# A change to a kernel

A Trainium2 kernel in Tile for eight cores. Each change is traced through the code before it is run; then its result is given, and at the end why.

## The inputs

From the reference program:

~~~python
D_MODEL = 2048
BATCH = 1
SEQ = 256
DEPTH = 1
CHUNK = 64
Q_BLOCK = 128
ROPE_THETA = 10000.0
EPS = 1e-6
DA_HEADS = 8
DA_HEAD_DIM = 128
DA_V_DIM = 2 * DA_HEAD_DIM
DA_QK_WIDTH = DA_HEADS * 2 * DA_HEAD_DIM
DA_WIDTH = DA_HEADS * DA_V_DIM
RW_HEAD_DIM = 64
RW_HEADS = D_MODEL // RW_HEAD_DIM
RW_WIDTH = RW_HEADS * RW_HEAD_DIM
RW_DECAY_RANK = max(32, int(round(math.sqrt(D_MODEL) * 1.8 / 32)) * 32)
RW_AAA_RANK = max(32, int(round(math.sqrt(D_MODEL) * 1.8 / 32)) * 32)
RW_GATE_RANK = max(32, int(round(0.6 * D_MODEL ** 0.8 / 32)) * 32)
RW_GN_EPS = 1e-5 * RW_HEAD_DIM
RW_TOTAL = 3 * RW_WIDTH + RW_DECAY_RANK + RW_AAA_RANK + RW_GATE_RANK
D_FF = -(-8 * D_MODEL // (3 * 256)) * 256
OFF_DA_Q = 0
OFF_DA_K = OFF_DA_Q + DA_QK_WIDTH
OFF_DA_V = OFF_DA_K + DA_QK_WIDTH
OFF_RW = OFF_DA_V + DA_WIDTH
OFF_GATE = OFF_RW + RW_TOTAL
N_IN = OFF_GATE + 2 * D_MODEL
kernel_name = "hybrid_diffattn_rwkv7_gated_block"
~~~

The reference program's inputs, by name, type and shape, before any split over the cores:

~~~text
x: bfloat16 [1, 256, 2048]
w_in: bfloat16 [1, 2048, 16832]
b_gate: bfloat16 [1, 4096]
g_mix_pre: bfloat16 [1, 2048]
g_mix_post: bfloat16 [1, 2048]
g_ffn_pre: bfloat16 [1, 2048]
g_ffn_post: bfloat16 [1, 2048]
da_lambda_q: bfloat16 [1, 2, 128]
da_lambda_k: bfloat16 [1, 2, 128]
da_subln_g: bfloat16 [1, 256]
rw_mu: bfloat16 [1, 6592]
rw_w0: bfloat16 [1, 2048]
rw_w_up: bfloat16 [1, 96, 2048]
rw_a0: bfloat16 [1, 2048]
rw_a_up: bfloat16 [1, 96, 2048]
rw_g_up: bfloat16 [1, 256, 2048]
rw_k_k: bfloat16 [1, 2048]
rw_k_a: bfloat16 [1, 2048]
rw_r_k: bfloat16 [1, 32, 64]
rw_ln_w: bfloat16 [1, 2048]
rw_ln_b: bfloat16 [1, 2048]
w_branch_a: bfloat16 [1, 2048, 2048]
w_branch_b: bfloat16 [1, 2048, 2048]
w_out: bfloat16 [1, 2048, 2048]
w_ffn_in: bfloat16 [1, 2048, 11264]
w_ffn_out: bfloat16 [1, 5632, 2048]
~~~

## The kernel

This version passes the check below. Parts that the changes do not touch are left out, as marked.

~~~python
import math
import numpy as np
import ml_dtypes
import concourse.bass as bass
from concourse import mybir
from contextlib import ExitStack
ACT = mybir.ActivationFunctionType
ALU = mybir.AluOpType
AX = mybir.AxisListType
BF = mybir.dt.bfloat16
F32 = mybir.dt.float32
ALL8 = ("core_a", "core_b", "hbm")
# ... lines 13 to 22 left out
def _consts():
    i = np.arange(128)
    same = (i[:, None] // 64) == (i[None, :] // 64)
    eye = np.eye(128)
# ... lines 27 to 49 left out
def kernel(tc, ins, outs):
    nc = tc.nc
    V, S, G, PE, SY = nc.vector, nc.scalar, nc.gpsimd, nc.tensor, nc.sync
    out = outs[0]
    mm = PE.matmul
    P = 128
    with tc.sbuf_pool(name="cst", bufs=1) as cp, \
         tc.sbuf_pool(name="wts", bufs=1) as wp, \
         tc.sbuf_pool(name="act", bufs=1) as ap, \
         tc.psum_pool(name="pacc", bufs=3) as pacc, \
         tc.psum_pool(name="prw", bufs=3) as prw, \
         tc.psum_pool(name="pat", bufs=2) as pat:
        def acc_tile(name):
            return pacc.tile([P, 2, 256], F32, name=name, tag="acc")
        def rw_tile(name, shape=(P, 512), dt=F32):
            return prw.tile(list(shape), dt, name=name, tag="rw")
        def at_tile(name, shape=(P, 512), dt=F32):
            return pat.tile(list(shape), dt, name=name, tag="at")
        ph1 = ExitStack()
        ph2 = ExitStack()
        p1a = ph1.enter_context(tc.sbuf_pool(name="ph1a", bufs=1))
        p1 = ph1.enter_context(tc.sbuf_pool(name="ph1", bufs=1))
# ... lines 72 to 79 stand in the diff
        cst_d = nc.inline_tensor(data, name="cst_tab")
        cst = cp.tile([P, data.shape[1]], BF, name="cst")
        def C(n):
            o, w = offs[n]
# ... lines 84 to 101 stand in the diff
        pid = SY.partition_id()
        W = ins["w_in"][0].rearrange("(k p) c -> p k c", p=P)
        wlow = ap.tile([P, 16, 128], BF, name="wlow", tag="wl")
        SY.dma_start(out=wlow[:], in_=W[:, :, bass.ds(pid * 56 + 12288, 128)])
        def load_w_dyn(name, off, pieces=2):
            t = wtile(name)
            n = 16 // pieces
            for i in range(pieces):
                SY.dma_start(out=t[:, i * n:(i + 1) * n, :],
                             in_=W[:, i * n:(i + 1) * n, bass.ds(pid * 256 + off, 256)])
# ... lines 112 to 121 stand in the diff
        vrow(56, ins["rw_a0"][0], 2)
        vrow(58, ins["rw_k_k"][0], 2)
        vrow(60, ins["rw_k_a"][0], 2)
        vrow(62, ins["rw_r_k"][0].rearrange("h d -> (h d)"), 2)
        vrow(64, ins["rw_ln_w"][0], 2)
        vrow(66, ins["rw_ln_b"][0], 2)
        vrow(75, ins["da_subln_g"][0], 2)
        vrow(16, ins["g_mix_post"][0], 16)
        vrow(32, ins["g_ffn_pre"][0], 16)
        wr = load_w_dyn("wr", 6144)
        SY.dma_start(out=cst[:, 128:], in_=cst_d[:, 128:])
        wv = load_w_dyn("wv", 10240)
        wu, au, gu = ins["rw_w_up"][0], ins["rw_a_up"][0], ins["rw_g_up"][0]
# ... lines 135 to 149 left out
        for T in range(2):
# ... lines 151 to 164 left out
        wov = ins["w_out"][0].rearrange("(k p) c -> p k c", p=P)
        for i in range(2):
            SY.dma_start(out=wo[:, :, i * 1024:(i + 1) * 1024], in_=wov[:, :, i * 1024:(i + 1) * 1024])
        FI = ins["w_ffn_in"][0].rearrange("(k p) c -> p k c", p=P)
        wfi = []
        for i in range(2):
            pair = []
            for gu_ in range(2):
                t = wtile(f"wf{i}{gu_}")
                for h in range(2):
                    SY.dma_start(out=t[:, h * 8:h * 8 + 8, :],
                                 in_=FI[:, h * 8:h * 8 + 8, bass.ds(pid * 704 + 5632 * gu_ + i * 256, 256)])
# ... lines 177 to 197 stand in the diff
                s = cc.sems[sem_i[0]]
# ... lines 199 to 205 stand in the diff
            V.tensor_copy(gmT[:], gps_[:])
            pT = cp.tile([P, 128], F32, name="pT")
            def pv(j):
                return pT[:, j:j + 1]
# ... lines 210 to 258 stand in the diff
                G.memset(pb[:, 1:2], 0.0)
# ... lines 260 to 289 stand in the diff
                S.activation(thw[:, f * 256:(f + 1) * 256], zw[:, f, :], ACT.Tanh, scale=0.5, bias=dv(8 + f))
# ... lines 291 to 304 stand in the diff
            L = p1a.tile([P, 512], F32, name="L", tag="L")
# ... lines 306 to 374 stand in the diff
            vps = rw_tile("vps", (P, 4, 128))
            for T in range(2):
# ... lines 377 to 405 stand in the diff
            mask_bd = C("bd").unsqueeze(1).broadcast_to([P, 2, 128])
# ... lines 407 to 413 stand in the diff
                for f in range(2):
# ... lines 415 to 421 stand in the diff
                for f in range(2):
                    for p in range(2):
                        mm(ps[:, f * 2 + p, :], AR[:, f * 2 + T, 0, :],
                           Bz[:, p, f * 256 + T * 128:f * 256 + T * 128 + 128], start=True, stop=True)
                XX = tp.tile([P, 4, 128], BF, name=f"XX{T}")
                V.tensor_tensor(XX[:], ps[:], mask_lo, ALU.mult)
                amat(AKs[T], Kz, T, 0, mask_us)
                Z = tp.tile([P, 4, 128], BF, name=f"Z{T}")
                ps = rw_tile("avps", (P, 4, 64))
                for f in range(2):
                    for p in range(2):
                        mm(ps[:, f * 2 + p, :], AKs[T][:, f * 2 + p, :], Vu[:, T, f, p * 64:p * 64 + 64], start=True, stop=True)
                S.copy(Z[:, :, 64:128], ps[:])
                G.tensor_copy(Z[:, :, 0:64], KAt[:, T].rearrange("p b c d -> p (b c) d"))
                XT = ABs[T]
                yield
                for lev in range(6):
                    if lev < 5:
                        xtp = rw_tile("xtp", (P, 4, 128))
                        for h in range(4):
                            mm(xtp[:, h, :], XX[:, h, :], XT[:, h, :], start=True, stop=True)
                        nxt = tp.tile([P, 4, 128], BF, name=f"XT{T}")
                        S.copy(nxt[:], xtp[:])
                        if lev < 4:
                            xp = rw_tile("xp", (P, 4, 128))
# ... lines 447 to 456 stand in the diff
                    if lev < 5:
                        zn = tp.tile([P, 4, 128], BF, name=f"Z{T}")
                        V.tensor_tensor(zn[:], zps[:], Z[:], ALU.add)
                        Z, XT = zn, nxt
                        if lev < 4:
                            XX = nx
                    else:
                        V.tensor_tensor(Wc[:, T], zps[:, :, 0:64], Z[:, :, 0:64], ALU.add)
                        V.tensor_tensor(Uu[:, T], zps[:, :, 64:128], Z[:, :, 64:128], ALU.add)
                    yield
# ... lines 467 to 490 stand in the diff
                for f in range(2):
                    proj(a[:, f, :], w, f * 128)
                if i == 0:
                    cr = p1.tile([P, 256], BF, name="cr")
                    sr = p1.tile([P, 256], BF, name="sr")
                    V.tensor_tensor(cr[:], C("cos"), rbc[:], ALU.mult)
                    V.tensor_tensor(sr[:], C("sin"), rbc[:], ALU.mult)
                ro = p1.tile([P, 2, 256], BF, name=f"ro{i}")
                ra = tp.tile([P, 2, 256], BF, name="ra", bufs=1)
                rb = tp.tile([P, 2, 256], BF, name="rb")
                qb = tp.tile([P, 2, 256], BF, name="qb", bufs=1)
                S.copy(qb[:], a[:])
                V.tensor_tensor(ra[:], qb[:], cr[:].unsqueeze(1).broadcast_to([P, 2, 256]), ALU.mult)
                G.tensor_tensor(rb[0:64], qb[64:128], sr[64:128].unsqueeze(1).broadcast_to([64, 2, 256]), ALU.mult)
                G.tensor_tensor(rb[64:128], qb[0:64], sr[0:64].unsqueeze(1).broadcast_to([64, 2, 256]), ALU.mult)
                V.tensor_tensor(ro[:], ra[:], rb[:], ALU.add)
                qk.append(ro)
            qr, kr = qk
            a = acc_tile("vv")
            vt = p1.tile([P, 2, 256], BF, name="vt")
            for t in range(2):
# ... lines 512 to 517 stand in the diff
                PE.transpose(xops[:, k, :], xow[:, k * 128:(k + 1) * 128], eye[0:32, 0:32])
            S.copy(xoT[:].rearrange("p t f b -> p f t b"), xops[:].rearrange("p f (t b) -> p f t b", t=2))
            ll = cp.tile([P, 2, 128], F32, name="ll")
            l2 = cp.tile([P, 2], F32, name="l2")
            lam = cp.tile([P, 1], F32, name="lam")
            G.tensor_tensor(ll[:], lam_t[:, 0:2, :], lam_t[:, 2:4, :], ALU.mult)
            V.tensor_reduce(l2[:], ll[:], AX.X, ALU.add)
            with tc.issue_after((pre6).ins):
                S.activation(l2[:], l2[:], ACT.Exp)
            V.tensor_tensor(lam[:], l2[:, 1:2], l2[:, 0:1], ALU.subtract)
# ... lines 528 to 534 stand in the diff
                    mm(sps[:, c, 0:nk], qr[:, c, t * 128:(t + 1) * 128], kr[:, c, 0:nk], start=True, stop=False)
                    mm(sps[:, c, 0:nk], C("mL"), C("mR")[:, 256 - nk:256], start=False, stop=True)
                nb = tp.tile([P, 2], F32, name="nb")
                V.tensor_reduce(nb[:], sps[:, :, 0:nk], AX.X, ALU.max, negate=True)
                V.tensor_scalar(nb[:], nb[:], scale, None, ALU.mult)
                pe = tp.tile([P, 2, 256], F32, name="pe", bufs=1)
                sm = tp.tile([P, 2], F32, name="sm")
                for c in range(2):
                    S.activation(pe[:, c, 0:nk], sps[:, c, 0:nk], ACT.Exp, scale=scale, bias=nb[:, c:c + 1], accum_out=sm[:, c:c + 1])
                V.reciprocal(sm[:], sm[:])
                V.tensor_tensor(sm[:, 1:2], sm[:, 1:2], lam[:], ALU.mult)
                pd = tp.tile([P, 256], BF, name="pd")
                V.tensor_scalar(pe[:, 0, 0:nk], pe[:, 0, 0:nk], sm[:, 0:1], None, ALU.mult)
                V.scalar_tensor_tensor(pd[:, 0:nk], pe[:, 1, 0:nk], sm[:, 1:2], pe[:, 0, 0:nk], ALU.mult, ALU.add)
                tps = at_tile("ptps", (P, 2, 128), BF)
# ... lines 550 to 553 left out
                ops_ = at_tile("ops", (P, 256))
                for b in range(t + 1):
                    mm(ops_[:], pdT[:, b, :], vt[:, b, :], start=b == 0, stop=b == t)
                so = tp.tile([P, 1], F32, name="so")
                rs = tp.tile([P, 1], F32, name="rs")
                oj = tp.tile([P, 256], BF, name="oj")
                S.activation(oj[:], ops_[:], ACT.Square, accum_out=so[:])
                V.tensor_scalar(so[:], so[:], 1.0 / 256, 1e-5, ALU.mult, ALU.add)
                G.tensor_tensor(rs[:], so[:], mhalf[:, 0:1], ALU.pow)
                on = tp.tile([P, 256], BF, name="on")
                V.tensor_scalar(on[:], ops_[:], rs[:], None, ALU.mult)
                otp = at_tile("otp", (P, 2, 128), BF)
# ... lines 566 to 571 stand in the diff
            for i, w in enumerate((wga, wgb)):
                a = acc_tile(f"g{i}")
                gt = ap.tile([P, 2, 256], BF, name=f"gate{i}")
                for f in range(2):
                    proj(a[:, f, :], w, f * 128)
                    gp = p1a.tile([P, 256], F32, name=f"gp{i}{f}", tag="tha" if f == 0 else "rn") if i == 0 else p1.tile([P, 256], F32, name=f"gp{i}{f}")
                    V.tensor_tensor(gp[:], a[:, f, :], rbc[:], ALU.mult)
                    gts.append((gt[:, f, :], gp, dv(16 + 2 * i + f)))
                tg.append(gt)
            Uz2 = p1a.tile([P, 2, 4, 128], BF, name="Uz2", tag="L")
            Wz2 = p1a.tile([P, 2, 4, 128], BF, name="Wz2", tag="thw")
            V.memset(Uz2[:], 0.0)
            V.memset(Wz2[:], 0.0)
            DG = p1.tile([P, 3, 2, 128], BF, name="DG")
            Gmm = p1.tile([P, 3, 2, 128], BF, name="Gmm")
            M1 = p1.tile([P, 3, 2, 128], BF, name="M1")
# ... lines 588 to 604 stand in the diff
                for f in range(2):
                    mm(ps[:, f, :], Khz[:, q, T, f, :], Vu[:, T, f, :], start=True, stop=False)
                    mm(ps[:, f, :], Bhz[:, q, T, f, :], Uu[:, T, 2 * f:2 * f + 2, :].rearrange("p a b -> p (a b)"), start=False, stop=True)
                V.tensor_tensor(Gmm[:, c], ps[:], mask_bd, ALU.mult)
                if c:
                    ps = rw_tile("mps", (P, 2, 128))
                    for f in range(2):
                        mm(ps[:, f, :], Wc[:, T, 2 * f:2 * f + 2, :].rearrange("p a b -> p (a b)"), Bhz[:, q, T, f, :], start=True, stop=False)
                        mm(ps[:, f, :], eye, DG[:, c, f, :], start=False, stop=True)
                    V.tensor_tensor(M1[:, c], ps[:], mask_bd, ALU.mult)
            def chain(c):
                ps = rw_tile("sps", (P, 2, 128))
                for f in range(2):
                    mm(ps[:, f, :], eye, Gmm[:, c, f, :], start=True, stop=False)
                    mm(ps[:, f, :], M1[:, c, f, :], ST[c][:, f, :], start=False, stop=True)
                sn = p1.tile([P, 2, 128], BF, name=f"S{c + 1}")
                V.tensor_copy(sn[:], ps[:])
                ST.append(sn[:])
            def pad(T):
# ... lines 624 to 631 stand in the diff
                    for p in range(2):
                        mm(ps[:, f, :], Wz2[:, T, 2 * f + p, :], ABr[T][:, 2 * f + p, :], start=p == 0, stop=p == 1)
                V.tensor_tensor(Rh[:, T], ps[:], ARv[:, T, :, 1, :], ALU.add)
            glv = gT[:].rearrange("p (f t b) -> p t f b", f=2, b=128)
            prv = bv[:].rearrange("p (f t b) -> p t f b", f=2, b=128)
            vlt = p1.tile([P, 2, 2, 128], F32, name="vlt", tag="nn")
            ysqt = p1.tile([P, 2, 2, 128], BF, name="ysqt", tag="sq")
            def y_out(T):
                ysq = ysqt[:, T]
                yp = []
                for f in range(2):
                    yps = rw_tile("yps", (P, 128))
# ... lines 644 to 684 left out
            p2 = ph2.enter_context(tc.sbuf_pool(name="ph2", bufs=1, reuse_waits="tile"))
            tp = ph2.enter_context(tc.sbuf_pool(name="tp2", bufs=2, reuse_waits="tile"))
# ... lines 687 to 689 left out
            SRC = [p2.tile([P, 8, 16, 16], BF, name=f"SRC{T}") for T in range(2)]
# ... lines 691 to 696 left out
            for T in range(2):
# ... lines 698 to 704 left out
                for j in range(4):
# ... lines 706 to 710 left out
                    dst = SRC[T][:, :, 4 * j:4 * j + 4, :].rearrange("p s f t -> p f s t")
                    src = a[:].rearrange("p f (s t) -> p f s t", t=16)
                    if j % 2 == 0:
                        V.tensor_copy(dst, src)
                    else:
                        lcp = S.copy(dst, src)
                sm_ = cc.sems[sem_i[0]]
                sem_i[0] += 1
# ... lines 719 to 736 stand in the diff
                for h in range(2):
                    SY.dma_start(out=t[:, h * 8:h * 8 + 8, :],
                                 in_=FI[:, h * 8:h * 8 + 8, bass.ds(pid * 704 + 5632 * gu_ + 448, 256)])
                w45.append(t)
            w5 = p2.tile([P, 16, 2, 64], BF, name="w5")
            for gu_ in range(2):
                V.tensor_copy(w5[:, :, gu_, :], w45[gu_][:, :, 192:256])
            FO = ins["w_ffn_out"][0].rearrange("(r c) n -> r c n", c=704)
# ... lines 745 to 770 left out
            for T in range(2):
# ... lines 772 to 790 left out
                S.activation(sq2[:], x1[:], ACT.Square)
                for f in range(16):
                    mm(st2[:], onesb[:], sq2[:, f, :], start=f == 0, stop=f == 15)
                r2o = rs16(st2, f"r2o{T}")
                bcast(R2[:, T], r2o[:], "R p f -> S p R f", R2[:, T])
                x1t = p2.tile([16, 2048], BF, name=f"x1t{T}")
                for h in range(2):
                    xps = at_tile(f"x1ps{T}{h}", (16, 8, 128), BF)
                    for f in range(8):
                        PE.transpose(xps[:, f, :], x1[:, h * 8 + f, :], eye)
                    V.tensor_copy(x1t[:, h * 1024:(h + 1) * 1024], xps[:].rearrange("p a b -> p (a b)"))
                bcast(x1d[T][:, :], x1t[:], "R p f -> S (R p) f", x1d[T][:, :])
# ... lines 803 to 808 stand in the diff
                u = tp.tile([P, 256], BF, name="uu")
                def v(t):
                    w = t[0:n, 0:shape * 128]
                    return w if shape == 1 else w.rearrange("p (a b) -> p a b", b=128)
                V.tensor_tensor(v(g), gps, r2g, ALU.mult)
                with tc.issue_after((pre18b).ins):
                    S.activation(v(sg), v(g), ACT.Silu)
                V.tensor_tensor(v(u), ups, r2u, ALU.mult)
                V.tensor_tensor(dst, v(sg), v(u), ALU.mult)
# ... lines 818 to 824 left out
            for T in range(2):
# ... lines 826 to 846 left out
                sm_ = cc.sems[sem_i[0]]
                sem_i[0] += 1
                inc = cc.remote_dma_broadcast_einops(F3[T][0:64, 1:9, :], fo[T][2][:], remote_sem=sm_, repeat="R p f -> S p R f")
                inc += cc.remote_dma_broadcast_einops(F3[T][64:128, 0:8, :], fo[T][2][:], remote_sem=sm_, repeat="R p f -> S p R f")
                cc.wait_inc(sm_, inc, acquire=[F3[T][:]])
# ... lines 852 to 889 left out
~~~

## The check

Each version is built for the chip and then run in the instruction-level simulator with its race detector on. The run must end, and the outputs must be finite and agree with the reference within bounds. A version can fail by a data race, a semaphore race, a deadlock, NaN or inf, wrong values, a read of memory that it has not written, or a refusal by the build. The simulator fills memory that was never written with NaN and refuses most reads of bytes that still belong to an earlier tile. Tile gives a tile its slot at its first write; tiles of one tag take their slots in the order in which the code first writes them, while other ready work may be reordered; a deadlock over slots is found when the kernel is built.

## Change 1, to the kernel above

~~~diff
--- before.py
+++ after.py
@@ -72,8 +72,13 @@
         tp = ph1.enter_context(tc.sbuf_pool(name="tp1", bufs=2))
         xt = p1.tile([P, 2, 2048], BF, name="xt", tag="big")
         LOW = ap.tile([P, 8, 256], BF, name="LOW", tag="LOW")
+        cont = ap.tile([P, 4096], BF, name="cont", tag="cont")
+        wup = cont[:, 0:512].rearrange("p (a b) -> p a b", a=2)
+        aup = cont[:, 512:1280].rearrange("p (a b) -> p a b", a=3)
+        gup = cont[:, 1280:2560].rearrange("p (a b) -> p a b", a=5)
+        sgl = cont[:, 2560:3840].rearrange("p (a b) -> p a b", a=5)
         OA = ap.tile([P, 8, 512], BF, name="OA", tag="OA")
-        NW = 9
+        NW = 8
         def wtile(name):
             return wp.tile([P, 16, 256], BF, name=name, tag="w", bufs=NW)
         data, offs = _consts()
@@ -84,18 +89,14 @@
             return cst[:, o:o + w]
         pra = p1.tile([16, 128], BF, name="pra")
         prm = cp.tile([P, 128], BF, name="prm")
-        wup = p1a.tile([P, 2, 256], BF, name="wup")
-        aup = p1a.tile([P, 3, 256], BF, name="aup")
-        gup = p1a.tile([P, 5, 256], BF, name="gup")
         V.memset(prm[:], 0.0)
         V.memset(LOW[64:128], 0.0)
-        for t in (wup, aup, gup):
-            V.memset(t[:], 0.0)
+        V.memset(cont[:, 0:2560], 0.0)
         x = ins["x"][0]
         xv = x.rearrange("(t p) c -> p t c", p=P)
+        S.dma_start(out=cst[:, 0:128], in_=cst_d[:, 0:128])
         S.dma_start(out=xt[:, :, 0:512], in_=xv[:, :, 0:512])
         SY.dma_start(out=xt[:, :, 512:1024], in_=xv[:, :, 512:1024])
-        S.dma_start(out=cst[:, 0:128], in_=cst_d[:, 0:128])
         SY.dma_start(out=xt[:, :, 1024:1536], in_=xv[:, :, 1024:1536])
         S.dma_start(out=pra[:], in_=ins["g_mix_pre"][0].rearrange("(r c) -> r c", c=128))
         S.dma_start(out=xt[:, :, 1536:2048], in_=xv[:, :, 1536:2048])
@@ -112,10 +113,10 @@
             return t
         def vrow(r, apv, n):
             G.dma_start(out=prm[r:r + n, :], in_=apv.rearrange("(r c) -> r c", c=128))
-        wk = load_w_dyn("wk", 8192)
         for j, o in ((48, 0), (50, 2048), (52, 4096)):
             SY.dma_start(out=prm[j:j + 2, :], in_=ins["rw_mu"][0, bass.ds(pid * 256 + o, 256)].rearrange("(r c) -> r c", c=128))
         SY.dma_start(out=prm[72:73, 0:56], in_=ins["rw_mu"][0, bass.ds(pid * 56 + 6144, 56)].rearrange("(r c) -> r c", r=1))
+        wk = load_w_dyn("wk", 8192)
         for j, o in ((68, 0), (70, 2048)):
             SY.dma_start(out=prm[j:j + 2, :], in_=ins["b_gate"][0, bass.ds(pid * 256 + o, 256)].rearrange("(r c) -> r c", c=128))
         vrow(54, ins["rw_w0"][0], 2)
@@ -177,21 +178,20 @@
                 pair.append(t)
             wfi.append(pair)
         eye = C("eye")
+        onesb = cp.tile([P, 128], BF, name="onesb")
+        onesf = cp.tile([P, 128], F32, name="onesf")
         eyef = cp.tile([P, 128], F32, name="eyef")
-        onesf = cp.tile([P, 128], F32, name="onesf")
-        onesb = cp.tile([P, 128], BF, name="onesb")
-        V.tensor_copy(eyef[:], eye)
         V.memset(onesf[:], 1.0)
         V.memset(onesb[:], 1.0)
+        V.tensor_copy(eyef[:], eye)
         kcon = cp.tile([P, 4], F32, name="kcon")
-        V.memset(kcon[:, 0:1], -0.5)
         V.memset(kcon[:, 1:2], 1e-6)
         V.memset(kcon[:, 2:3], 10.0 * math.log(2.0))
         V.memset(kcon[:, 3:4], 64e-5)
         mhalf = cp.tile([P, 2], F32, name="mhalf")
         V.memset(mhalf[:], -0.5)
         colA = ExitStack()
-        cc = colA.enter_context(tc.collective(replica_groups=[list(range(8))], shared_outs=[LOW[:], OA[:]], sems=2))
+        cc = colA.enter_context(tc.collective(replica_groups=[list(range(8))], shared_outs=[LOW[:]], sems=1))
         if True:
             sem_i = [0]
             def bcast(dst, src, pattern, acquire):
@@ -199,7 +199,9 @@
                 sem_i[0] += 1
                 inc = cc.remote_dma_broadcast_einops(dst, src, remote_sem=s, repeat=pattern)
                 cc.wait_inc(s, inc, acquire=[acquire])
-            xg = ap.tile([P, 16, 256], BF, name="xg", tag="xg")
+            man = ExitStack()
+            man.enter_context(tc.manual_schedule(engines={mybir.EngineType.PE, mybir.EngineType.Activation}))
+            xg = p1.tile([P, 16, 256], BF, name="xg")
             gmT = cp.tile([P, 16], F32, name="gmT")
             gps_ = at_tile("gps_", (P, 16))
             mm(gps_[:], pra[:], eye[0:16, 0:16], start=True, stop=True)
@@ -210,49 +212,54 @@
             ss = cp.tile([P, 2], F32, name="ss")
             ss4 = cp.tile([P, 2, 2], F32, name="ss4")
             rstd = cp.tile([P, 2], F32, name="rstd")
+            tsrc = {}
             for kb in range(4):
-                ps = rw_tile(f"xps{kb}", (P, 4, 2, 128), BF)
-                for k4 in range(4):
-                    for t in range(2):
-                        k = kb * 4 + k4
-                        PE.transpose(ps[:, k4, t, :], xt[:, t, k * 128:(k + 1) * 128], eye)
+                ps = (rw_tile if kb < 3 else at_tile)(f"xps{kb}", (P, 4, 2, 128), BF)
                 for k4 in range(4):
                     k = kb * 4 + k4
-                    src = ps[:, k4].rearrange("p b c -> p (b c)")
-                    if k4 == 3:
-                        S.activation(xg[:, k, :], src, ACT.Copy, scale=gmT[:, k:k + 1])
-                    else:
-                        V.tensor_scalar(xg[:, k, :], src, gmT[:, k:k + 1], None, ALU.mult)
-            for t in range(2):
-                for hf in range(2):
-                    junk = tp.tile([P, 1024], BF, name="junk", bufs=1)
-                    S.activation(junk[:], xt[:, t, hf * 1024:(hf + 1) * 1024], ACT.Square, accum_out=ss4[:, hf, t:t + 1])
+                    for t in range(2):
+                        PE.transpose(ps[:, k4, t, :], xt[:, t, k * 128:(k + 1) * 128], eye)
+                    tsrc[k] = ps[:, k4].rearrange("p b c -> p (b c)")
+            def sqr(t, hf):
+                junk = p1.tile([P, 1024], BF, name="junk", tag="junk")
+                S.activation(junk[:], xt[:, t, hf * 1024:(hf + 1) * 1024], ACT.Square, accum_out=ss4[:, hf, t:t + 1])
+            def evx(k):
+                S.activation(xg[:, k, :], tsrc[k], ACT.Copy, scale=gmT[:, k:k + 1])
+            sqr(0, 0)
+            sqr(1, 0)
+            evx(3)
+            evx(7)
+            sqr(0, 1)
+            evx(11)
+            sqr(1, 1)
+            for k in range(16):
+                if k not in (3, 7, 11):
+                    V.tensor_scalar(xg[:, k, :], tsrc[k], gmT[:, k:k + 1], None, ALU.mult)
             V.tensor_tensor(ss[:], ss4[:, 0], ss4[:, 1], ALU.add)
             V.tensor_scalar(ss[:], ss[:], 1.0 / 2048, 1e-6, ALU.mult, ALU.add)
             G.tensor_tensor(rstd[:], ss[:], mhalf[:], ALU.pow)
             dg = cp.tile([P, 2, 128], F32, name="dg")
             for t in range(2):
                 V.tensor_scalar(dg[:, t, :], eyef[:], rstd[:, t:t + 1], None, ALU.mult)
+            def proj(ps, w, c0, rhs=xg):
+                for k in range(16):
+                    mm(ps, w[:, k, c0:c0 + 128], rhs[:, k, :], start=k == 0, stop=k == 15)
+            lps = at_tile("lps", (P, 256))
+            proj(lps[:], wlow, 0)
+            a1 = acc_tile("a1")
+            proj(a1[:, 0, :], wk, 0)
             rps = at_tile("rps", (P, 256))
             mm(rps[:], onesf[:], dg[:].rearrange("p a b -> p (a b)"), start=True, stop=True)
             rbc = cp.tile([P, 256], F32, name="rbc")
             V.tensor_copy(rbc[:], rps[:])
-            pps = at_tile("pps", (P, 128))
+            pps = rw_tile("pps", (P, 128))
             mm(pps[:], prm[:], eye, start=True, stop=True)
             V.tensor_copy(pT[:], pps[:])
             dp = cp.tile([P, 32], F32, name="dp")
             V.tensor_scalar(dp[:, 0:6], pT[:, 48:54], -1.0, 1.0, ALU.mult, ALU.add)
             V.tensor_scalar(dp[:, 6:7], pT[:, 72:73], -1.0, 1.0, ALU.mult, ALU.add)
-            V.tensor_scalar(dp[:, 8:12], pT[:, 54:58], 0.5, None, ALU.mult)
-            V.tensor_scalar(dp[:, 12:14], pT[:, 60:62], 0.5, None, ALU.mult)
-            V.tensor_scalar(dp[:, 14:16], pT[:, 60:62], -0.5, 1.0, ALU.mult, ALU.add)
-            V.tensor_scalar(dp[:, 16:20], pT[:, 68:72], 0.5, None, ALU.mult)
-            V.tensor_scalar(dp[:, 20:22], pT[:, 75:77], 0.8, None, ALU.mult)
             def dv(j):
                 return dp[:, j:j + 1]
-            def proj(ps, w, c0, rhs=xg):
-                for k in range(16):
-                    mm(ps, w[:, k, c0:c0 + 128], rhs[:, k, :], start=k == 0, stop=k == 15)
             def shift_mix(dst, ps, mu, om, n=P):
                 pb = tp.tile([P, 258], BF, name="pb", bufs=3)
                 pm = tp.tile([P, 256], BF, name="pm", bufs=3)
@@ -260,30 +267,36 @@
                 V.tensor_tensor(pb[:, 2:258], ps, rbc[:], ALU.mult)
                 S.activation(pm[:], pb[:, 1:257], ACT.Copy, scale=mu)
                 V.scalar_tensor_tensor(dst, pb[0:n, 2:258], om[0:n], pm[0:n, :], ALU.mult, ALU.add)
-            lps = acc_tile("lps")
-            proj(lps[:, 0, :], wlow, 0)
             lowx = ap.tile([64, 256], BF, name="lowx")
-            shift_mix(lowx[:], lps[:, 0, :], pv(72), dv(6), 64)
+            shift_mix(lowx[:], lps[:], pv(72), dv(6), 64)
             bcast(LOW[0:64], lowx[:], "R p f -> S p R f", LOW[:])
+            V.tensor_scalar(dp[:, 8:12], pT[:, 54:58], 0.5, None, ALU.mult)
+            V.tensor_scalar(dp[:, 12:14], pT[:, 60:62], 0.5, None, ALU.mult)
+            V.tensor_scalar(dp[:, 14:16], pT[:, 60:62], -0.5, 1.0, ALU.mult, ALU.add)
+            V.tensor_scalar(dp[:, 16:20], pT[:, 68:72], 0.5, None, ALU.mult)
+            V.tensor_scalar(dp[:, 20:22], pT[:, 75:77], 0.8, None, ALU.mult)
             rx = p1.tile([P, 2, 256], BF, name="rx")
             kx = p1.tile([P, 2, 256], BF, name="kx")
             vx = p1.tile([P, 2, 256], BF, name="vx")
-            for i, (dst, w) in ((1, (kx, wk)), (0, (rx, wr)), (2, (vx, wv))):
-                a = acc_tile(f"a{i}")
-                for f in range(2):
-                    proj(a[:, f, :], w, f * 128)
-                    shift_mix(dst[:, f, :], a[:, f, :], pv(48 + 2 * i + f), dv(2 * i + f))
             thl = p1a.tile([P, 2, 256], BF, name="thl")
-            sgl = p1a.tile([P, 5, 256], BF, name="sgl")
+            kk = p1a.tile([P, 512], BF, name="kk", tag="kk")
+            sq = p1.tile([P, 512], BF, name="sq", tag="sq")
+            proj(a1[:, 1, :], wk, 128)
+            shift_mix(kx[:, 0, :], a1[:, 0, :], pv(50), dv(2))
+            shift_mix(kx[:, 1, :], a1[:, 1, :], pv(51), dv(3))
+            for f in range(2):
+                V.tensor_scalar(kk[:, f * 256:(f + 1) * 256], kx[:, f, :], pv(58 + f), None, ALU.mult)
+            V.tensor_tensor(sq[:], kk[:], kk[:], ALU.mult)
+            a0 = acc_tile("a0")
+            proj(a0[:, 0, :], wr, 0)
+            proj(a0[:, 1, :], wr, 128)
             S.activation(thl[:], LOW[:, 0:2, :], ACT.Tanh)
-            S.activation(sgl[:], LOW[:, 3:8, :], ACT.Tanh, scale=0.5)
-            G.tensor_scalar(sgl[:], sgl[:], 0.5, 0.5, ALU.mult, ALU.add)
-            last_tanh = []
+            shift_mix(rx[:, 0, :], a0[:, 0, :], pv(48), dv(0))
+            shift_mix(rx[:, 1, :], a0[:, 1, :], pv(49), dv(1))
             thw = p1a.tile([P, 512], F32, name="thw", tag="thw")
             tha = p1a.tile([P, 512], BF, name="tha", tag="tha")
             zw = rw_tile("zw", (P, 2, 256))
             za = rw_tile("za", (P, 2, 256))
-            zg = rw_tile("zg", (P, 2, 256))
             for f in range(2):
                 for s in range(2):
                     mm(zw[:, f, :], wup[:, s, f * 128:(f + 1) * 128], thl[:, s, :], start=s == 0, stop=s == 1)
@@ -291,14 +304,13 @@
             for f in range(2):
                 for s in range(3):
                     mm(za[:, f, :], aup[:, s, f * 128:(f + 1) * 128], LOW[:, 1 + s, :], start=s == 0, stop=s == 2)
-                lt = S.activation(tha[:, f * 256:(f + 1) * 256], za[:, f, :], ACT.Tanh, scale=0.5, bias=dv(10 + f))
-            for f in range(2):
-                for s in range(5):
-                    mm(zg[:, f, :], gup[:, s, f * 128:(f + 1) * 128], sgl[:, s, :], start=s == 0, stop=s == 4)
-            with tc.issue_after((lt).ins):
-                pre6 = S.preload_act_table_set("natural_log_exp_and_others")
-            gT = p1.tile([P, 512], BF, name="gT")
-            S.copy(gT[:], zg[:].rearrange("p a b -> p (a b)"))
+                S.activation(tha[:, f * 256:(f + 1) * 256], za[:, f, :], ACT.Tanh, scale=0.5, bias=dv(10 + f))
+            S.activation(sgl[:], LOW[:, 3:8, :], ACT.Tanh, scale=0.5)
+            pre6 = S.preload_act_table_set("natural_log_exp_and_others")
+            nps = rw_tile("nps")
+            mm(nps[:], C("bd"), sq[:], start=True, stop=True)
+            a2 = acc_tile("a2")
+            proj(a2[:, 0, :], wv, 0)
             c_dec = math.exp(-0.5) / 2
             lw = thw
             V.tensor_scalar(lw[:], thw[:], -c_dec, -c_dec, ALU.mult, ALU.add)
@@ -306,69 +318,49 @@
             V.tensor_tensor_scan(L[:], C("rst"), lw[:], 0.0, ALU.mult, ALU.add)
             Lx = lw
             V.tensor_tensor(Lx[:], L[:], lw[:], ALU.subtract)
-            kk = p1a.tile([P, 512], BF, name="kk")
-            sq = p1.tile([P, 512], BF, name="sq", tag="sq")
-            for f in range(2):
-                V.tensor_scalar(kk[:, f * 256:(f + 1) * 256], kx[:, f, :], pv(58 + f), None, ALU.mult)
-            V.tensor_tensor(sq[:], kk[:], kk[:], ALU.mult)
-            nps = rw_tile("nps")
-            mm(nps[:], C("bd"), sq[:], start=True, stop=True)
             nn = p1.tile([P, 512], F32, name="nn", tag="nn")
             V.tensor_scalar(nn[:], nps[:], 1e-24, float(2 ** 20), ALU.max, ALU.mult)
-            with tc.issue_after((pre6).ins):
-                S.activation(nn[:], nn[:], ACT.Ln)
             rn = p1a.tile([P, 512], BF, name="rn", tag="rn")
-            S.activation(rn[:], nn[:], ACT.Exp, scale=-0.5, bias=kcon[:, 2:3])
             Gp = p1.tile([P, 512], BF, name="Gp", tag="Gp")
             Gm = p1.tile([P, 512], BF, name="Gm")
             Gx = p1.tile([P, 512], BF, name="Gx", tag="Gx")
             GC = cp.tile([P, 8], F32, name="GC")
-            with tc.issue_after((pre6).ins):
-                S.activation(Gx[:], Lx[:], ACT.Exp)
-            with tc.issue_after((pre6).ins):
-                S.activation(Gm[:], L[:], ACT.Exp, scale=-1.0)
-            with tc.issue_after((pre6).ins):
-                S.activation(GC[:], L[:].rearrange("p (c t) -> p c t", t=64)[:, :, 63], ACT.Exp)
-            with tc.issue_after((pre6).ins):
-                S.activation(Gp[:], L[:], ACT.Exp)
+            S.activation(nn[:], nn[:], ACT.Ln)
+            S.activation(rn[:], nn[:], ACT.Exp, scale=-0.5, bias=kcon[:, 2:3])
+            S.activation(Gm[:], L[:], ACT.Exp, scale=-1.0)
+            S.activation(Gx[:], Lx[:], ACT.Exp)
+            S.activation(Gp[:], L[:], ACT.Exp)
+            S.activation(GC[:], L[:].rearrange("p (c t) -> p c t", t=64)[:, :, 63], ACT.Exp)
+            shift_mix(vx[:, 0, :], a2[:, 0, :], pv(52), dv(4))
             kkn = kk
             V.tensor_tensor(kkn[:], kk[:], rn[:], ALU.mult)
+            an = p1a.tile([P, 512], BF, name="an")
+            V.tensor_scalar(an[:], tha[:], -0.5, -0.5, ALU.mult, ALU.add)
+            kb_ = an
+            V.tensor_tensor(kb_[:], kkn[:], an[:], ALU.mult)
             AR = p1.tile([P, 4, 2, 128], BF, name="AR")
             def v4(t):
                 return t[:].rearrange("p (a b) -> p a b", b=128)
+            Kz = p1.tile([P, 2, 512], BF, name="Kz")
+            Bz = p1.tile([P, 2, 512], BF, name="Bz")
+            G.memset(Bz[:], 0.0)
+            G.memset(Kz[:], 0.0)
+            for p in range(2):
+                sl = slice(64 * p, 64 * p + 64)
+                V.tensor_tensor(Bz[sl, p, :], kb_[sl, :], Gm[sl, :], ALU.mult)
             V.tensor_tensor(AR[:, :, 0, :], v4(kkn), v4(Gx), ALU.mult)
-            V.tensor_tensor(AR[:, :, 1, :], rx[:].rearrange("p f (t b) -> p (f t) b", b=128), v4(Gp), ALU.mult)
-            an = p1a.tile([P, 512], BF, name="an")
-            G.tensor_scalar(an[:], tha[:], -0.5, -0.5, ALU.mult, ALU.add)
-            kb_ = an
-            V.tensor_tensor(kb_[:], kkn[:], an[:], ALU.mult)
             ak = p1a.tile([P, 512], BF, name="ak")
             for f in range(2):
                 V.tensor_scalar(ak[:, f * 256:(f + 1) * 256], tha[:, f * 256:(f + 1) * 256], dv(12 + f), dv(14 + f), ALU.mult, ALU.add)
             kp = ak
             V.tensor_tensor(kp[:], kx[:].rearrange("p a b -> p (a b)"), ak[:], ALU.mult)
-            Kz = p1.tile([P, 2, 512], BF, name="Kz")
-            Bz = p1.tile([P, 2, 512], BF, name="Bz")
-            G.memset(Kz[:], 0.0)
-            G.memset(Bz[:], 0.0)
-            for p in range(2):
-                sl = slice(64 * p, 64 * p + 64)
-                V.tensor_tensor(Bz[sl, p, :], kb_[sl, :], Gm[sl, :], ALU.mult)
             for p in range(2):
                 sl = slice(64 * p, 64 * p + 64)
                 V.tensor_tensor(Kz[sl, p, :], kp[sl, :], Gm[sl, :], ALU.mult)
-            Gh = p1.tile([P, 512], BF, name="Gh")
-            V.tensor_tensor(Gh[:].rearrange("p (c t) -> p c t", t=64), Gm[:].rearrange("p (c t) -> p c t", t=64),
-                            GC[:].unsqueeze(2).broadcast_to([P, 8, 64]), ALU.mult)
-            Kh = p1.tile([P, 512], BF, name="Kh", tag="Kh")
-            Bh = p1.tile([P, 512], BF, name="Bh", tag="Bh")
-            V.tensor_tensor(Bh[:], kb_[:], Gh[:], ALU.mult)
-            V.tensor_tensor(Kh[:], kp[:], Gh[:], ALU.mult)
-            rr = p1.tile([P, 512], BF, name="rr")
-            for f in range(2):
-                G.tensor_scalar(rr[:, f * 256:(f + 1) * 256], rx[:, f, :], pv(62 + f), None, ALU.mult)
-            rkr = rr
-            G.tensor_tensor(rkr[:], rr[:], kp[:], ALU.mult)
+            proj(a2[:, 1, :], wv, 128)
+            shift_mix(vx[:, 1, :], a2[:, 1, :], pv(53), dv(5))
+            man.close()
+            V.tensor_tensor(AR[:, :, 1, :], rx[:].rearrange("p f (t b) -> p (f t) b", b=128), v4(Gp), ALU.mult)
             Vz = p1.tile([P, 2, 2, 2, 128], BF, name="Vz")
             G.memset(Vz[:], 0.0)
             Vu = p1.tile([P, 2, 2, 128], BF, name="Vu")
@@ -377,29 +369,12 @@
                 for f in range(2):
                     mm(vps[:, T * 2 + f, :], vx[:, f, T * 128:(T + 1) * 128], C("cen"), start=True, stop=True)
             S.copy(Vu[:].rearrange("p a b c -> p (a b) c"), vps[:])
-            Vzf = Vz[:].rearrange("p a b c d -> p (a b) (c d)")
-            Vuf = Vu[:].rearrange("p a b c -> p (a b) c")
-            G.tensor_copy(Vzf[:, :, 0:64], Vuf[:, :, 0:64])
-            G.tensor_copy(Vzf[:, :, 192:256], Vuf[:, :, 64:128])
             KAt = p1a.tile([P, 2, 2, 2, 64], BF, name="KAt")
             tps = rw_tile("tps", (P, 4, 128), BF)
             for T in range(2):
                 for f in range(2):
                     PE.transpose(tps[:, T * 2 + f, :], AR[:, f * 2 + T, 0, :], eye)
-            V.tensor_copy(KAt[:].rearrange("p a b c d -> p (a b) (c d)"), tps[:])
-            Khz = p1.tile([P, 2, 2, 2, 128], BF, name="Khz")
-            Bhz = p1.tile([P, 2, 2, 2, 128], BF, name="Bhz")
-            G.memset(Khz[:], 0.0)
-            G.memset(Bhz[:], 0.0)
-            for src, dst in ((Kh, Khz), (Bh, Bhz)):
-                tps = rw_tile("tps", (P, 4, 128), BF)
-                for T in range(2):
-                    for f in range(2):
-                        o = f * 256 + T * 128
-                        PE.transpose(tps[:, T * 2 + f, :], src[:, o:o + 128], eye)
-                for q in range(2):
-                    sl = slice(64 * q, 64 * q + 64)
-                    S.copy(dst[sl, q].rearrange("p a b c -> p (a b) c"), tps[sl])
+            S.copy(KAt[:].rearrange("p a b c d -> p (a b) (c d)"), tps[:])
             mask_us = C("ups").unsqueeze(1).broadcast_to([P, 4, 128])
             mask_ui = C("upi").unsqueeze(1).broadcast_to([P, 4, 128])
             mask_lo = C("lo").unsqueeze(1).broadcast_to([P, 4, 128])
@@ -407,7 +382,7 @@
             ABK = p1.tile([P, 8, 4, 128], BF, name="ABK", tag="big")
             ABs, AKs, ABr, AKr = ([ABK[:, 2 * j + T] for T in range(2)] for j in range(4))
             Wc = p1.tile([P, 2, 4, 64], BF, name="Wc", tag="Gp")
-            Uu = p1.tile([P, 2, 4, 64], BF, name="Uu", tag="Bh")
+            Uu = p1.tile([P, 2, 4, 64], BF, name="Uu", tag="Gx")
             Uz, Wz = [None, None], [None, None]
             def amat(dst, Xz, T, part, mask):
                 ps = rw_tile("amps", (P, 4, 128))
@@ -415,7 +390,10 @@
                     for p in range(2):
                         o = f * 256 + T * 128
                         mm(ps[:, f * 2 + p, :], Xz[:, p, o:o + 128], AR[:, f * 2 + T, part, :], start=True, stop=True)
-                V.tensor_tensor(dst, ps[:], mask, ALU.mult)
+                if mask is None:
+                    S.copy(dst, ps[:])
+                else:
+                    V.tensor_tensor(dst, ps[:], mask, ALU.mult)
             def chunk_solve(T):
                 amat(ABs[T], Bz, T, 0, mask_us)
                 ps = rw_tile("xps", (P, 4, 128))
@@ -447,10 +425,7 @@
                             for h in range(4):
                                 mm(xp[:, h, :], XT[:, h, :], XX[:, h, :], start=True, stop=True)
                             nx = tp.tile([P, 4, 128], BF, name=f"XX{T}")
-                            if T == 0:
-                                S.copy(nx[:], xp[:])
-                            else:
-                                V.tensor_copy(nx[:], xp[:])
+                            S.copy(nx[:], xp[:])
                     zps = rw_tile("zps", (P, 4, 128))
                     for h in range(4):
                         mm(zps[:, h, :], XT[:, h, :], Z[:, h, :], start=True, stop=True)
@@ -467,24 +442,19 @@
             def bonus():
                 bps = rw_tile("bps")
                 mm(bps[:], C("bd"), rkr[:], start=True, stop=True)
-                V.tensor_tensor(bv[:], bps[:], vx[:].rearrange("p a b -> p (a b)"), ALU.mult)
+                S.copy(bv[:], bps[:])
+                G.tensor_tensor(bv[:], bv[:], vx[:].rearrange("p a b -> p (a b)"), ALU.mult)
                 for f in range(2):
                     sl = slice(f * 256, f * 256 + 256)
-                    V.scalar_tensor_tensor(bv[:, sl], bv[:, sl], pv(66 + f), gT[:, sl], ALU.add, ALU.mult)
-                    V.tensor_scalar(gT[:, sl], gT[:, sl], pv(64 + f), None, ALU.mult)
+                    S.activation(bv[:, sl], bv[:, sl], ACT.Identity, bias=pv(66 + f))
+                G.tensor_tensor(bv[:], bv[:], gT[:], ALU.mult)
+                for f in range(2):
+                    sl = slice(f * 256, f * 256 + 256)
+                    S.activation(gT[:, sl], gT[:, sl], ACT.Copy, scale=pv(64 + f))
             def rparts(T):
-                amat(ABr[T], Bz, T, 1, mask_ui)
-                amat(AKr[T], Kz, T, 1, mask_ui)
-            g0, g1 = chunk_solve(0), chunk_solve(1)
-            next(g0)
-            next(g0)
-            next(g1)
-            for _ in range(5):
-                next(g0)
-                next(g1)
-            next(g1)
-            rparts(0)
-            rparts(1)
+                for dst, Xz in ((AKr[T], Kz), (ABr[T], Bz)):
+                    amat(dst, Xz, T, 1, None)
+                    G.tensor_tensor(dst, dst, mask_ui, ALU.mult)
             qk = []
             for i, w in enumerate((wq, wkk)):
                 a = acc_tile(f"qk{i}")
@@ -512,6 +482,12 @@
                 for k in range(16):
                     mm(a[:, t, :], xg[:, k, t * 128:(t + 1) * 128], wvv[:, k, :], start=k == 0, stop=k == 15)
                 S.activation(vt[:, t, :], a[:, t, :], ACT.Copy, scale=rstd[:, t:t + 1])
+            g0, g1 = chunk_solve(0), chunk_solve(1)
+            next(g0)
+            next(g0)
+            next(g1)
+            next(g0)
+            next(g1)
             xoT = cp.tile([P, 2, 16, 16], BF, name="xoT")
             xops = at_tile("xops", (P, 16, 32), BF)
             for k in range(16):
@@ -528,7 +504,7 @@
             V.tensor_scalar(lam[:], lam[:], -0.2, None, ALU.add)
             scale = 128 ** -0.5
             oaT = ap.tile([P, 2, 256], BF, name="oaT")
-            for t in range(2):
+            def softmax(t):
                 nk = 128 * (t + 1)
                 sps = at_tile("sps", (P, 2, 256))
                 for c in range(2):
@@ -566,6 +542,65 @@
                 for f in range(2):
                     PE.transpose(otp[:, f, :], on[:, f * 128:(f + 1) * 128], eye)
                     S.activation(oaT[:, f, t * 128:(t + 1) * 128], otp[:, f, :], ACT.Copy, scale=dv(20 + f))
+            softmax(0)
+            next(g0)
+            next(g1)
+            next(g0)
+            next(g1)
+            softmax(1)
+            next(g0)
+            next(g1)
+            next(g0)
+            next(g1)
+            next(g1)
+            rparts(0)
+            rparts(1)
+            Gh = p1.tile([P, 512], BF, name="Gh")
+            V.tensor_tensor(Gh[:].rearrange("p (c t) -> p c t", t=64), Gm[:].rearrange("p (c t) -> p c t", t=64),
+                            GC[:].unsqueeze(2).broadcast_to([P, 8, 64]), ALU.mult)
+            Kh = p1.tile([P, 512], BF, name="Kh", tag="Kh")
+            Bh = p1.tile([P, 512], BF, name="Bh", tag="Bh")
+            V.tensor_tensor(Bh[:], kb_[:], Gh[:], ALU.mult)
+            V.tensor_tensor(Kh[:], kp[:], Gh[:], ALU.mult)
+            Khz = p1.tile([P, 2, 2, 2, 128], BF, name="Khz")
+            Bhz = p1.tile([P, 2, 2, 2, 128], BF, name="Bhz")
+            G.memset(Khz[:], 0.0)
+            G.memset(Bhz[:], 0.0)
+            for src, dst in ((Kh, Khz), (Bh, Bhz)):
+                tps = rw_tile("tps", (P, 4, 128), BF)
+                for T in range(2):
+                    for f in range(2):
+                        o = f * 256 + T * 128
+                        PE.transpose(tps[:, T * 2 + f, :], src[:, o:o + 128], eye)
+                for q in range(2):
+                    sl = slice(64 * q, 64 * q + 64)
+                    S.copy(dst[sl, q].rearrange("p a b c -> p (a b) c"), tps[sl])
+            Vzf = Vz[:].rearrange("p a b c d -> p (a b) (c d)")
+            Vuf = Vu[:].rearrange("p a b c -> p (a b) c")
+            G.tensor_copy(Vzf[:, :, 0:64], Vuf[:, :, 0:64])
+            G.tensor_copy(Vzf[:, :, 192:256], Vuf[:, :, 64:128])
+            V.tensor_scalar(sgl[:], sgl[:], 0.5, 0.5, ALU.mult, ALU.add)
+            zg = rw_tile("zg", (P, 2, 256))
+            for f in range(2):
+                for s in range(5):
+                    mm(zg[:, f, :], gup[:, s, f * 128:(f + 1) * 128], sgl[:, s, :], start=s == 0, stop=s == 4)
+            gT = p1.tile([P, 512], BF, name="gT")
+            S.copy(gT[:], zg[:].rearrange("p a b -> p (a b)"))
+            rr = p1.tile([P, 512], BF, name="rr")
+            for f in range(2):
+                V.tensor_scalar(rr[:, f * 256:(f + 1) * 256], rx[:, f, :], pv(62 + f), None, ALU.mult)
+            rkr = rr
+            G.tensor_tensor(rkr[:], rr[:], kp[:], ALU.mult)
+            colA.close()
+            OB = ap.tile([P, 2, 8, 256], BF, name="OB", tag="cont")
+            H2 = ap.tile([P, 2, 8, 256], BF, name="H2")
+            R2 = ap.tile([P, 2, 8, 16], F32, name="R2")
+            RX = [ap.tile([P, 8, 256], BF, name="RX0", tag="LOW"), ap.tile([P, 8, 256], BF, name="RX1", tag="wl")]
+            x1d = [nc.dram_tensor(f"x1_all{T}", [128, 2048], BF) for T in range(2)]
+            colO = ExitStack()
+            cc = colO.enter_context(tc.collective(replica_groups=[list(range(8))], shared_outs=[
+                OA[:], OB[:], RX[0][:], RX[1][:], H2[:], R2[:], x1d[0][:, :], x1d[1][:, :]], sems=11))
+            sem_i[0] = 0
             bcast(OA[:], oaT[:].rearrange("p a b -> p (a b)"), "R p f -> S p R f", OA[:])
             tg = []
             gts = []
@@ -588,17 +623,11 @@
             for c in (1, 2):
                 for f in range(2):
                     G.tensor_scalar(DG[:, c, f, :], eye, GC[:, f * 4 + c:f * 4 + c + 1], None, ALU.mult)
-            bv = p1.tile([P, 512], BF, name="bv", tag="Gx")
+            bv = p1a.tile([P, 512], BF, name="bv", tag="kk")
             bonus()
             Rh = p1.tile([P, 2, 2, 128], BF, name="Rh", tag="Kh")
             ARv = AR[:].rearrange("p (f t) a b -> p t f a b", f=2)
             ST = [None, Gmm[:, 0]]
-            colA.close()
-            OB = ap.tile([P, 2, 8, 256], BF, name="OB", tag="xg")
-            RX = [ap.tile([P, 8, 256], BF, name="RX0", tag="LOW"), ap.tile([P, 8, 256], BF, name="RX1", tag="wl")]
-            colO = ExitStack()
-            cc = colO.enter_context(tc.collective(replica_groups=[list(range(8))], shared_outs=[OB[:], RX[0][:], RX[1][:]], sems=4))
-            sem_i[0] = 0
             def chunk_state(c):
                 T, q = c // 2, c % 2
                 ps = rw_tile("gps", (P, 2, 128))
@@ -624,8 +653,8 @@
                 for dz, du in ((Uz2, Uu), (Wz2, Wc)):
                     dzf = dz[:, T].rearrange("p (f c) i -> p f (c i)", f=2)
                     duf = du[:, T].rearrange("p (f c) i -> p f c i", f=2)
-                    G.tensor_copy(dzf[:, :, 0:64], duf[:, :, 0, :])
-                    G.tensor_copy(dzf[:, :, 192:256], duf[:, :, 1, :])
+                    S.copy(dzf[:, :, 0:64], duf[:, :, 0, :])
+                    S.copy(dzf[:, :, 192:256], duf[:, :, 1, :])
             def rhat(T):
                 ps = rw_tile("rhps", (P, 2, 128))
                 for f in range(2):
@@ -719,18 +748,11 @@
                 inc = cc.remote_dma_broadcast_einops(RX[T][:], SRC[T][:].rearrange("p s f t -> p s (f t)"),
                                                      remote_sem=sm_, rearrange="R p S f -> S p R f")
                 cc.wait_inc(sm_, inc, acquire=[RX[T][:]])
-            colO.close()
-            H2 = ap.tile([P, 2, 8, 256], BF, name="H2", tag="OA")
-            R2 = p2.tile([P, 2, 8, 16], F32, name="R2")
             F1 = [p2.tile([P, 8, 4, 128], BF, name=f"F1{T}") for T in range(2)]
             F2 = [p2.tile([P, 8, 128], BF, name=f"F2{T}") for T in range(2)]
             F3 = [p2.tile([P, 9, 128], BF, name=f"F3{T}") for T in range(2)]
-            x1d = [nc.dram_tensor(f"x1_all{T}", [128, 2048], BF) for T in range(2)]
             Y = [p2.tile([P, 8, 258], BF, name=f"Y{t}") for t in range(2)]
-            shared = [H2[:], R2[:], F1[0][:], F1[1][:], F2[0][:], F2[1][:], F3[0][:], F3[1][:],
-                      x1d[0][:, :], x1d[1][:, :], Y[0][:], Y[1][:]]
-            cc = ph2.enter_context(tc.collective(replica_groups=[list(range(8))], shared_outs=shared, sems=14))
-            sem_i[0] = 0
+            shared = [F1[0][:], F1[1][:], F2[0][:], F2[1][:], F3[0][:], F3[1][:], Y[0][:], Y[1][:]]
             w45 = []
             for gu_ in range(2):
                 t = wtile(f"w45{gu_}")
@@ -803,6 +825,9 @@
                 G.dma_start(out=X1[:, T, :], in_=x1d[T][:, :])
             with tc.issue_after((lex[-1]).ins):
                 pre18b = S.preload_act_table_set("silu_and_others")
+            colO.close()
+            cc = ph2.enter_context(tc.collective(replica_groups=[list(range(8))], shared_outs=shared, sems=8))
+            sem_i[0] = 0
             def glu(dst, gps, ups, r2g, r2u, n, shape):
                 g = tp.tile([P, 256], F32, name="gg")
                 sg = tp.tile([P, 256], BF, name="gs")
~~~

### Trace

1. Hunks in order.
   - `cont` [P,4096] bf16 replaces the tiles `wup`, `aup`, `gup`, `sgl`. `NW` goes from 9 to 8.
   - The memset becomes `cont[:, 0:2560]`. The `eye` DMA and the `wk` load move.
   - `onesb`/`onesf`/`eyef` are reordered, and `kcon[:, 0:1]` loses its memset. colA shares only LOW, with `sems=1`.
   - `manual_schedule` covers PE and Activation from `xg` to `man.close()`. `xg` moves to `p1`, `junk` to `p1`, and `xps3`, `lps`, `pps` change tags.
   - The projections, tanh block, Ln/Exp block, `Kz`/`Bz` and `an` are reordered. `Khz`, `Vz` copies, `rr`, `zg`, `gT` move later.
   - `amat` gains `mask=None`, `bonus` goes to ACT and Pool, `pad` to ACT. `Uu` takes tag `Gx`, `bv` takes `kk`.
   - The generators interleave with `softmax(t)`. colO opens earlier with 11 semaphores; the final collective opens later with 8.

2. `cont` columns: 512 = 2·256, 512..1280 = 3·256, 1280..2560 = 5·256, 2560..3840 = 5·256. The views do not overlap, and the memset covers exactly the three weights. `sgl` is first written whole by `S.activation(sgl[:], LOW[:, 3:8, :], ACT.Tanh, scale=0.5)`, then read by V and by the `zg` matmuls. No unwritten byte there. The weight DMAs are in left-out lines 135 to 149, under the same names. `OB` is 2·8·256·2 = 8192 bytes, as is `cont`, so the tag holds it.

3. Does `OB` take `cont` while `gup` is still wanted? The last readers are the `zg` matmuls, written before `colA.close()` and before `OB` exists. Peers write OB only inside colO, which names OB, RX0 and RX1. RX0's slot had LOW, last read by `za` and the `sgl` tanh; RX1's slot had `wlow`, read by `lps`, and after it `xow`, read by the `xops` transposes. All of these stand before the entry. The old code also opened colO on reused tags. What an entry does about slots is not printed, but every prior reader is earlier in the code, with a tile release behind it.

4. PSUM tags in the manual region.
   - `at` (2): `gps_`, `xps3`, `lps`, `rps`. `lps` needs `gps_` released by the `gmT` copy. `rps` needs `xps3` released by V's k = 12..15 copies, which `proj(lps)` already needs through `xg`.
   - `rw` (3): `xps0`, `xps1`, `xps2`, then `pps`, `zw`, `za`, `nps`. `pps` wants k = 0..2 on V and `evx(3)` on ACT; `zw` wants `evx(7)`; `za` wants `evx(11)`; `nps` wants the `pT` copy.
   - `acc` (3): `a1`, `a0`, `a2`, all free.
   None waits for a later PE instruction.

5. Can fixed PE and ACT order close a cycle? ACT runs sqr, sqr, evx 3, 7, sqr, evx 11, sqr, `pm` for lowx, `pm` for kx twice, `thl`, rx twice, tanh `thw`/`tha`/`sgl`, the table preload, Ln, Exps, vx0, vx1. PE runs `gps_`, transposes, lps, a1[0], rps, pps, a1[1], a0, zw, za, nps, a2[0], a2[1].
   - `rps` needs `dg`, hence all four `sqr`, which read `xt`; the later two stand behind `evx` 3, 7 and 11 on ACT, whose inputs come from `gps_` and the transposes, earlier on PE.
   - kx `pm` needs `a1[:,1]`'s bank free for V, which PE finishes before touching ACT output.
   - `thl` waits for LOW from eight cores; each core's `lowx` needs only lps, rps and pps, which precede every LOW-dependent matmul.
   - Ln needs `nps`, which PE issues after `za`; `nps` needs `sq`, from kx.
   - `a2[:,1]` must follow V's read of `a2[:,0]` in that bank. V's read needs `rbc` and a `pb` slot. vx0 is the sixth `pb`, on the slot of kx1, whose `pm` read precedes `thl`.
   No edge points backwards.

6. `NW = 8`: are there weight slots in a cycle? `wf00`, `wf01`, `wf10` and `wf11` come after the earlier weights. If eight precede them, they wait on `wk`, `wr`, `wv` and the fourth tile. `wv` is now released after `a2[:,1]`, which depends on the LOW broadcast through `zw`. A queue holding a blocked `wf10` load ahead of that broadcast would hang. The slot is granted at the first write, though, and other ready work may be placed ahead of the blocked load. The broadcast needs no weight slot, so the suspicion closes on placement. Lines 151 to 164 are left out, so the exact count is not seen.

7. Generators. `chunk_solve` yields once before the loop and six times in it: seven. g0: 2 + 1 + 2 + 2 = 7. g1: 1 + 1 + 2 + 2 + 1 = 7. Level 5 writes `Wc` and `Uu` before the seventh yield, and `rparts` follows. T=0's and T=1's `XX`, `Z` and `XT` tiles have separate names, and `at` tiles in `softmax` go through in code order.

8. Reused SBUF tags. `Uu` on `Gx`: 2·4·64·2 = 1024 bytes, and `Gx` is read only by `AR[:, :, 0, :]`, before the solve. `Wc` on `Gp`: `Gp` is read by `AR[:, :, 1, :]` right after `man.close()`. `bv` on `kk`: readers are `sq`, `kkn`, `kb_` and `AR`, all earlier. `Rh` on `Kh`: the transposes precede it. `Gh` needs `Gm`, `GC`, `kb_`, `kp`, none overwritten by then.

9. Values. `bonus`: bps·vx, then + pv(66), then ·gT, then gT·pv(64), the same as before with extra bf16 rounding. `rparts` copies unmasked to bf16, then Pool multiplies by the mask. Lower entries carry exp(L_i − L_j) across at most a 64-step segment, with lw between about −0.61 and 0, so near e^39 at most: finite in bf16, and a zero mask gives zero. Pool operands in the new lines (`bv`, `gT`, `dst`) are SBUF; PSUM is read by ACT and V only. The Trainium skill's PSUM page bars Pool from PSUM, and no new line breaks that. `Identity` with a per-partition bias is legal ACT work.

10. Removed `kcon[:, 0:1]`: printed readers use `kcon[:, 2:3]`; the left-out lines could read column 0 and are not guessed at. `zg`, `gT` and `rkr` are still written before `bonus`. `Khz`/`Bhz` memsets and copies precede `chunk_state`.

11. Semaphores. colA: one `bcast` of LOW, `sems=1`. The old totals were 2 + 4 + 14 = 20; the new are 1 + 11 + 8 = 20. colO takes OA (1), its old 4, and two each for R2, x1d and, by the count, H2: 1 + 4 + 6 = 11. The rest, 8, go to F1, F2, F3, Y. `sem_i` is reset at both entries. The printed R2 and x1d broadcasts and the X1 DMA stand before `colO.close()`; the printed F3 ones after the new entry.

12. Opening the last collective later: F and Y tiles may have memsets in left-out lines, now before the entry. Writing a tile locally before peers may touch it is the safer side. H2 and R2 are read after the close as plain local tiles, as OA was after colA.

13. Space in phase 1: act +8192 (`cont`) +8192 (`H2`) +1024 (`R2`) −8192 (`xg`); weights −8192; `p1` +8192 +2048; `p1a` −7680; `tp1` −2048. Net +1536 bytes per partition. Phase 2: +9216 − 8192 − 1024 = 0. The total cannot be formed.

14. Weighing: no printed line fails. The riskiest access is peers' writes into `OB` over `cont`, closed by the `zg` matmuls standing before `colA.close()` and colO's entry. Small risks remain in the 1536 bytes and in slot order with `NW = 8`. The forecast is a pass.

Verdict before the run: it passes the check (chance of passing: 72 in 100).

### Result

The version passed the check.

## Why change 1 passed

A near version deadlocked:

~~~text
concourse.bass_interp.DeadlockException: Deadlock detected!
Tile OB_1136 (needed by I-1141, InstRemoteDMABroadcastHostgenTriggerAnt from kernel.py::601) is waiting for a slot of tag 'cont' of pool 'act' (bufs=1); all of that tag's slots are held by cont_123.
Tile Bh_1095 (needed by I-1096, InstTensorTensor from kernel.py::563) is waiting for a slot of tag 'Bh' (without tag= or offset=, a tile's tag is its name) of pool 'ph1' (bufs=1); all of that tag's slots are held by Uu_572.
[cut]
~~~

From that version to this one:

~~~diff
--- before.py
+++ after.py
@@ -280,5 +280,5 @@
             vx = p1.tile([P, 2, 256], BF, name="vx")
             thl = p1a.tile([P, 2, 256], BF, name="thl")
-            kk = p1a.tile([P, 512], BF, name="kk")
+            kk = p1a.tile([P, 512], BF, name="kk", tag="kk")
             sq = p1.tile([P, 512], BF, name="sq", tag="sq")
             proj(a1[:, 1, :], wk, 128)
@@ -361,4 +361,5 @@
             shift_mix(vx[:, 1, :], a2[:, 1, :], pv(53), dv(5))
             man.close()
+            V.tensor_tensor(AR[:, :, 1, :], rx[:].rearrange("p f (t b) -> p (f t) b", b=128), v4(Gp), ALU.mult)
             Vz = p1.tile([P, 2, 2, 2, 128], BF, name="Vz")
             G.memset(Vz[:], 0.0)
@@ -382,5 +383,5 @@
             ABs, AKs, ABr, AKr = ([ABK[:, 2 * j + T] for T in range(2)] for j in range(4))
             Wc = p1.tile([P, 2, 4, 64], BF, name="Wc", tag="Gp")
-            Uu = p1.tile([P, 2, 4, 64], BF, name="Uu", tag="Bh")
+            Uu = p1.tile([P, 2, 4, 64], BF, name="Uu", tag="Gx")
             Uz, Wz = [None, None], [None, None]
             def amat(dst, Xz, T, part, mask):
@@ -553,5 +554,4 @@
             next(g1)
             next(g1)
-            V.tensor_tensor(AR[:, :, 1, :], rx[:].rearrange("p f (t b) -> p (f t) b", b=128), v4(Gp), ALU.mult)
             rparts(0)
             rparts(1)
@@ -624,5 +624,5 @@
                 for f in range(2):
                     G.tensor_scalar(DG[:, c, f, :], eye, GC[:, f * 4 + c:f * 4 + c + 1], None, ALU.mult)
-            bv = p1.tile([P, 512], BF, name="bv", tag="Gx")
+            bv = p1a.tile([P, 512], BF, name="bv", tag="kk")
             bonus()
             Rh = p1.tile([P, 2, 2, 128], BF, name="Rh", tag="Kh")
~~~

The likeliest place to break was the slot order around `Uu`. The last solve level writes it, and `chunk_state` reads it in a matmul with `Bhz[:, q, T, f, :]`. `Bhz` comes from `Bh`, whose writes the change moved after the solve.

The near version still had `Uu` on `tag="Bh"`. `Uu` was then written first, and `Bh` needed a slot that frees only after `chunk_state`, which itself needs `Bh`. The message names this pair: `Bh_1095` waits, and `Uu_572` holds the slot. The other line follows, likely through tag `rw`: `zg` comes after the `tps` tile that transposes `Bh`, so the reads of `gup` and `sgl` never finish and `OB_1136` waits for `cont_123`.

Here `tag="Gx"` gives `Uu` the slot of a tile last read by `AR[:, :, 0, :]`, before the solve. `bv` leaves that tag: `bonus()` writes it before `chunk_state` reads `Uu`, so with both on `Gx`, `bv` would wait for the readers of `Uu` (not run; no printed line makes `chunk_state` need `bv`, so a deadlock there is not shown). On `kk` it follows readers that are all earlier. The diff also moves `AR[:, :, 1, :]`, the last reader of `Gp`, ahead of the solve that writes `Wc` on that tag; no printed line of the message names that pair.

The rule comes from the stated checker behaviour: a slot is taken at first write, in code order within a tag. The message fits it. The chip is not settled by this pass.

The trace in hindsight. The forecast was right. Step 8 decided it: `Uu` on `Gx` and `bv` on `kk` follow tiles whose readers are earlier. It checked earlier readers only, not the moved `Bh` that the new tag avoids.

Two clauses are false, without effect on the verdict. Step 5 has PE finish `a1[:,1]` "before touching ACT output", but the projections read `xg`, whose blocks 3, 7 and 11 ACT writes in `evx`. Step 8 has `Gh` need `kb_` and `kp`, which `Bh` and `Kh` read, not `Gh`. Steps 3 and 14 closed `OB` over `cont` by "the zg matmuls standing before `colA.close()`"; the near version has that same order and `OB_1136` still waited, so the order keeps `OB` off `cont` but does not show that the wait ends.

Step 6 rested on lines left out and a guess about placement; steps 2, 10 and 12 also left doubts on unseen lines. The result settles them for this check, as it does the space in step 13 and the rounding in step 9.

To carry over. When a tile's first write moves past other work, check each tile sharing its tag: where the tag has one slot (`bufs=1`), whichever is now written first must have all its accesses free of any dependence on the later one.
